# A change to a kernel

A Trainium2 kernel in raw Bass. Each change is traced through the code before it is run; then its result is given, and at the end why.

## The inputs

From the reference program:

~~~python
D_MODEL = 1024
BATCH = 1
SEQ = 1024
DEPTH = 1
HEAD_DIM = 64
D_ATTN = D_MODEL // 2
D_RWKV = D_MODEL - D_ATTN
N_Q_HEADS = D_ATTN // HEAD_DIM
N_KV_HEADS = max(1, N_Q_HEADS // 4)
Q_PER_KV = N_Q_HEADS // N_KV_HEADS
D_KV = N_KV_HEADS * HEAD_DIM
WINDOW = 128
BLOCK = 128
N_BUCKETS = 32
MAX_DISTANCE = 128
N_RWKV_HEADS = D_RWKV // HEAD_DIM
LORA_DECAY = 64
LORA_ICLR = 64
LORA_GATE = 128
RWKV_COLS = 3 * D_RWKV + LORA_DECAY + LORA_ICLR + LORA_GATE
RWKV_SPLITS = (D_RWKV, 2 * D_RWKV, 3 * D_RWKV, 3 * D_RWKV + LORA_DECAY, 3 * D_RWKV + LORA_DECAY + LORA_ICLR)
D_IN = D_ATTN + 2 * D_KV + RWKV_COLS
D_FF = 4 * D_MODEL
CONV_WIDTH = 3
NORM_EPS = 1e-6
GN_EPS = 64e-5
NEG_INF = -1e30
CHUNK = 64
D_MIX = D_MODEL
GLA_W = D_MIX // 2
GLA_HEADS = 4
GLA_DV = GLA_W // GLA_HEADS
GLA_DK = GLA_DV // 2
GLA_QK_W = GLA_HEADS * GLA_DK
GLA_GATE_RANK = 16
GLA_GATE_TAU = 16.0
HGRN_W = D_MIX // 4
HGRN_HEADS = 4
HGRN_DV = HGRN_W // HGRN_HEADS
HGRN_DK = 64
SB_HEADS = 4
def setup_inputs(seed=0):
    out = dict(first_inputs(seed))
    for name, value in second_inputs(seed + 1).items():
        if name != "x":
            out[name + "_2"] = value
    return out
def setup_inputs(seed=0):
    import zlib
    import numpy as np
    out = dict(_drawn_inputs(seed))
    spreads = {}
    factors = {'norm_mix_post': 3.331,
     'norm_ffn_pre': 3.561,
     'norm_ffn_post': 43.399,
     'sinks': 26.303,
     'ln_x_g': 3.662,
     'ln_x_b': 3.699,
     'conv_b': 3.426,
     'b_ada_2': 5.946,
     'w_gla_gate2_2': 3.281,
     'b_gla_gate_2': 8.0,
     'gla_norm_w_2': 72.068,
     'hgrn_norm_w_2': 96.241}
    for name, (base, spread) in spreads.items():
        noise = np.random.default_rng([zlib.crc32(name.encode()), seed]).standard_normal(out[name].shape)
        drawn = base * np.exp(spread * noise) if base else spread * noise
        out[name] = __import__('jax').numpy.asarray(drawn.astype(out[name].dtype))
    for name, factor in factors.items():
        out[name] = (out[name] * factor).astype(out[name].dtype)
    return out
~~~

## The kernel

This version passes the check below. Parts that the changes do not touch are left out, as marked.

~~~python
from contextlib import ExitStack, contextmanager
import numpy as np
import concourse.bass as bass
from concourse import mybir
ACT = mybir.ActivationFunctionType
ALU = mybir.AluOpType
F32 = mybir.dt.float32
F32R = mybir.dt.float32r
U32 = mybir.dt.uint32
AX_X = mybir.AxisListType.X
P = 128
T = 1024
D = 1024
KT = D // P
NB = T // P
RC = 64
# ... lines 17 to 25 left out
N_GATE2, N_CHAN2, N_TOK2 = 8, 13, 8
# ... lines 27 to 41 left out
class InOrder:
# ... lines 43 to 49 left out
    def wait_ge(self, sem, value):
        self.settle()
        self.eng.wait_ge(sem, value)
# ... lines 53 to 59 left out
    def Fori(self, lo, hi):
        self.settle()
        with self.eng.Fori(lo, hi) as i:
            yield i
            self.settle()
def build(nc, dr, stop=99):
    with ExitStack() as ctx:
        sems = {}
        def S(name):
            if name not in sems:
                sems[name] = ctx.enter_context(nc.semaphore(name))
            return sems[name]
        def at(name, shape, unit, dt=F32, off=0):
            return nc.alloc_sbuf_tensor_at(name, shape, dt, offset=BASE + int(unit * UNIT) + off)
        w_raw = at("w_raw", [P, 2, KT, P], 0)
        w_hi = at("w_hi", [P, 2, KT, P], 2, F32R)
        w_lo = at("w_lo", [P, 2, KT, P], 4, F32R)
        x_hi = at("x_hi", [P, KT, T], 6, F32R)
        x_lo = at("x_lo", [P, KT, T], 14, F32R)
# ... lines 79 to 83 left out
        def par(name, a=0, n=None, p0=0, p1=P):
            c, w = COL[name]
            return cst[p0:p1, c + a:c + a + (w - a if n is None else n)]
# ... lines 87 to 99 left out
        proj = at("proj", [P, 20, T], 22)
        raw = at("raw", [P, 2, T], 42)
# ... lines 102 to 113 left out
        kkn = at("kkn", [P, 4, T], 6)
        kka = at("kka", [P, 4, T], 10)
        cum = at("cum", [P, 4, T], 14)
        rk = at("rk", [P, 4, T], 18)
        smask = at("smask", [P, T], 46)
        ut = at("ut", [P, 2, T], 42)
        tt_ = at("tt_", [P, 2, T], 44)
# ... lines 121 to 138 left out
        o1 = proj[:, 6:10, :]
# ... lines 140 to 144 left out
        f_acc = at("f_acc", [P, KT, T], 38)
        cg = at("cg", [P, T], 46)
        cv = at("cv", [P, T], 47)
        gv = at("gv", [P, T], 48)
        x2 = at("x2", [P, KT, T], 22)
# ... lines 150 to 155 stand in the diff
        g5 = at("g5", [P, 2, T], 14)
        lbt = at("lbt", [P, 2, T], 16)
        pl = Places((10, 22), (43, 49))
        e7 = pl("e7", [P, 2, 7, 4, P])
        s_m = pl("s_m", [P, 2, 8, P])
# ... lines 161 to 182 left out
        ps = ctx.enter_context(nc.psum_tensor("ps", [P, 8, 512], F32))
        def pair(b):
            return ps[:, b:b + 2, :].rearrange("p a b -> p (a b)")
        def rs_of(n):
            return pair(4 + 2 * (n % 2))
        sm = {}
        for name, w in (("eps", 1), ("silu_c", 8), ("ada", 24), ("omka", 4), ("kn", 64), ("kinv", 64),
# ... lines 190 to 200 left out
        mix_src = [proj[:, k, :] for k in range(4)] + [o1[:, k, :] for k in range(4)]
# ... lines 202 to 206 left out
        def _(sp):
# ... lines 208 to 211 left out
            with sp.Fori(1, N_TILES // 2) as i:
                for u in range(2):
                    g = sp.snap(2 * i + u)
                    src = dr["wall"][bass.ds(g, 1)]
                    sp.wait_ge(S("w_split"), 2 * i + u - 1)
                    load(src, u).then_inc(S(f"w_in{u}"), 16)
# ... lines 218 to 221 left out
        def _(pool):
            def split(g, u, turn, first=False):
                pool.wait_ge(S(f"w_in{u}"), turn * 16)
                if not first:
                    pool.wait_ge(S("gemm_mm"), g - 1)
                nc.gpsimd.tensor_tensor(w_hi[:, u, :, :], w_raw[:, u, :, :],
                                        sm["one"].unsqueeze(2).to_broadcast([P, KT, P]), ALU.mult).then_inc(S("w_hi_done"), 1)
                pool.wait_ge(S("w_hi_done"), g + 1)
                nc.gpsimd.tensor_tensor(w_lo[:, u, :, :], w_raw[:, u, :, :], w_hi[:, u, :, :].bitcast(F32),
# ... lines 231 to 234 left out
            for u in range(2):
                split(u, u, 1, first=True)
            last = G_OUT2 + 1
            with pool.Fori(1, last // 2) as i:
# ... lines 239 to 241 left out
            def exponents(b, s, first=False):
                pool.wait_ge(S("blk_stage"), b + 1)
                if not first:
# ... lines 245 to 254 left out
            exponents(0, 0, first=True)
            exponents(1, 1)
            with pool.Fori(1, NB // 2) as i:
# ... lines 258 to 261 left out
            with pool.Fori((last + 2 + last % 2) // 2, N_TILES // 2) as i:
                for u in range(2):
                    split(2 * i + u, u, i + 1)
            for g in range(N_TILES // 2 * 2, N_TILES):
                split(g, g % 2, g // 2 + 1)
        @block.tensor
        def _(pe):
            mm = nc.tensor.matmul
# ... lines 270 to 297 stand in the diff
                    for h in range(2):
                        last = mm(rs_of(n)[:, h * 512:(h + 1) * 512], par("mean_all").to_broadcast([P, P]),
                                  pairs_of[n][:, j % 2, h * 512:(h + 1) * 512], start=(j == 0), stop=(j == 3),
                                  skip_group_check=True)
                    last.then_inc(S("norm_mm"), 1)
# ... lines 303 to 306 left out
            norm_sum(0)
            pe.wait_ge(S("bias_cp"), 1)
            gemm(0, 0, x_hi, x_lo, first=True, parts=0)
            gemm(1, 1, x_hi, x_lo, first=True)
# ... lines 311 to 323 stand in the diff
            if stop <= 1:
                return
            pe.wait_ge(S("gemm_evac"), 20)
            def scores(b, s, first=False):
                kb0 = 1 if first else 0
                pe.wait_ge(S("att_stage"), b + 1)
                for g in range(2):
                    if not first:
# ... lines 332 to 337 left out
            def attend(b, s, first=False, second=False, last_one=False):
                kb0 = 1 if first else 0
                if not last_one:
                    scores(b + 1, 1 - s)
                for g in range(2):
                    pe.wait_ge(S("att_p"), 2 * b + g + 1)
                    if not (first and g == 0):
                        pe.wait_ge(S("attT_cp"), 2 * b + g)
                    for kb in range(kb0, 2):
                        for m in range(4):
                            last = nc.tensor.transpose(ps[:, 4 + kb, m * P:(m + 1) * P],
                                                       sc[:, g, m, kb * P:(kb + 1) * P], par("ident"))
                    last.then_inc(S("attT_mm"), 1)
                for g in range(2):
                    pe.wait_ge(S("attT_cp"), 2 * b + g + 1)
                    if first and g == 0:
                        pe.wait_ge(S("ada_done"), 1)
                    elif not (first or second) and g == 0:
                        pe.wait_ge(S("att_out"), 2 * b - 2)
# ... lines 357 to 360 left out
            scores(0, 0, first=True)
            attend(0, 0, first=True)
            attend(1, 1, second=True)
            with pe.Fori(1, NB // 2 - 1) as i:
                for s in range(2):
                    attend(2 * i + s, s)
            attend(NB - 2, 0)
# ... lines 368 to 376 stand in the diff
                    t = slice(h * 512, (h + 1) * 512)
# ... lines 378 to 388 stand in the diff
                        c = (m * NB + t) * 2 + h
# ... lines 390 to 400 stand in the diff
            five = {n: pe.alloc_register(f"five{n}") for n in range(1, 6)}
            with pe.Fori(0, 8) as i:
                for n, r in two.items():
                    pe.reg_mov(r, 2 * i + n)
# ... lines 405 to 407 left out
                for s in range(2):
                    hold(S("ch_prep"), two[s + 1])
                    z = 4 * s
                    for m, q in H2:
# ... lines 412 to 414 left out
                        mm(ps[q, z + 2, 256 + m * 64:256 + m * 64 + 64], b_ch[q, s, m, :], par("ident")[q, q],
                           start=True, stop=True)
                        mm(ps[q, z + 3, m * 64:m * 64 + 64], v_ch[q, s, m, :], par("ident")[q, q], start=True, stop=True)
                        last = mm(ps[q, z + 3, 256 + m * 64:256 + m * 64 + 64], k_ch[q, s, m, :], par("ident")[q, q],
# ... lines 419 to 467 left out
            for m in range(4):
# ... lines 469 to 475 left out
                for t in range(NB):
                    last = mm(ps[:, 4, (m * NB + t) * 2:(m * NB + t) * 2 + 2], osq[:, m % 2, t * P:(t + 1) * P],
# ... lines 478 to 482 left out
            for m in range(4):
                if m:
                    pe.wait_ge(S("of_done"), m)
                spread(sm["kinv"], m, 0)
                for h in range(2):
                    t = slice(h * 512, (h + 1) * 512)
                    mm(ps[:, 2 + h, :], par("halves"), rk2[:, m, t], start=True, stop=True)
                    last = mm(ps[:, 5 + h, :], par("w_gate", m * P, P), proj[:, 19, t], start=True, stop=True)
# ... lines 491 to 493 left out
            gemm(G_OUT, 0, x_hi, x_lo, parts=8)
            gemm(G_OUT + 1, 1, x_hi, x_lo)
            with pe.Fori(G_OUT // 2 + 1, G_FFN // 2) as i:
                for u in range(2):
                    gemm(2 * i + u, u, x_hi, x_lo)
            norm_sum(1)
            norm_sum(2)
            with pe.Fori(0, FFN_GROUPS) as gr:
                with pe.Fori(0, GROUP) as j:
                    g = pe.snap(G_FFN + 3 * GROUP * gr + 2 * j)
                    for u in range(2):
                        gemm(g + u, u, x_hi, x_lo, parts=None if u else 16)
                with pe.Fori(0, GROUP // 2) as j:
                    g = pe.snap(G_FFN + 3 * GROUP * gr + 2 * GROUP + 2 * j)
                    pe.wait_ge(S("f_lo_done"), 8 * gr + 8)
                    for u in range(2):
                        gemm(g + u, u, f_hi, f_lo)
# ... lines 511 to 514 left out
            gemm(G_IN2, 0, x_hi, x_lo, parts=24)
            gemm(G_IN2 + 1, 1, x_hi, x_lo)
            with pe.Fori(G_IN2 // 2 + 1, (G_IN2 + N_GATE2 + N_CHAN2 - 1) // 2) as i:
                for u in range(2):
                    gemm(2 * i + u, u, x_hi, x_lo)
# ... lines 520 to 528 stand in the diff
                    last = mm(ps[:, 2 * m + h, :], par("w_gla2", m * P, P, 0, 16), proj2[0:16, 8, h * 512:(h + 1) * 512],
                              start=True, stop=True)
                last.then_inc(S("gla_mm"), 1)
            pe.wait_ge(S("lsig"), 4)
            pe.sem_inc(S("lev_mm"), 2)
            pe.sem_inc(S("ds2_mm"), 1)
            def gla_block(b, s, last=False):
                if not last:
                    pe.wait_ge(S("kh_done"), b + 1)
                    pe.wait_ge(S("khT_cp"), b + 1)
                    for m in range(4):
                        i_ = nc.tensor.transpose(ps[:, 6, m * P:(m + 1) * P], kh[:, m, :], par("ident"))
                    i_.then_inc(S("khT_mm"), 1)
                for l in range(8):
# ... lines 543 to 546 left out
                    for h in range(8):
                        q = slice(64 * (h % 2), 64 * (h % 2) + 64)
# ... lines 549 to 555 left out
                    if l == 4 and not last:
                        pe.wait_ge(S("khT_cp"), b + 2)
                        pe.wait_ge(S("st2_upd"), b + 1)
                        for h in range(4):
                            q = slice(64 * (h % 2), 64 * (h % 2) + 64)
# ... lines 561 to 568 left out
                for h in range(4):
                    o = ps[:, 4 + h % 2, (h // 2) * P:(h // 2 + 1) * P]
                    q = slice(64 * (h % 2), 64 * (h % 2) + 64)
                    mm(o, v_b[:, s, h, :], s_m[:, s, 4 * (h % 2) + h // 2, :], start=True, stop=False)
                    mm(o, st2[q, (h // 2) * P:(h // 2 + 1) * P], qe[q, s, h // 2, :], start=False, stop=True)
                for h in range(4):
                    q = slice(64 * (h % 2), 64 * (h % 2) + 64)
# ... lines 576 to 582 left out
            with pe.Fori(1, NB // 2 - 1) as i:
                for s in range(2):
                    gla_block(2 * i + s, s)
            gla_block(NB - 2, 0)
            gla_block(NB - 1, 1, last=True)
# ... lines 588 to 635 left out
            for k in range(6):
                if k >= 2:
                    pe.wait_ge(S("hn_out"), k - 1)
                spread(hn_r, k, 2 + 2 * (k % 2)).then_inc(S("hn_bc"), 1)
            if stop <= 5:
                return
            g0 = G_OUT2
            gemm(g0, g0 % 2, x_hi, x_lo, parts=32)
            gemm(g0 + 1, (g0 + 1) % 2, x_hi, x_lo)
            with pe.Fori(1, 4) as i:
                for u in range(2):
                    gemm(2 * i + (g0 + u), (g0 + u) % 2, x_hi, x_lo)
            norm_sum(5)
        @block.scalar
        def _(eng):
            act = InOrder(eng)
            fn = act.op(nc.scalar.activation)
            def copy(out, in_):
                return fn(out, in_, ACT.Copy)
            def take(sem, value):
                act.wait_ge(sem, value)
                copy(sm["took"], sm["one"])
            def norm(n, src, ready):
                for k in range(KT):
# ... lines 660 to 662 left out
                    fn(sq_of[n][:, k % 2, :], src(k), ACT.Square).then_inc(S("norm_sq"), 1)
                act.wait_ge(S("norm_mm"), 4 * n + 4)
                fn(rs_of(n), rs_of(n), ACT.Sqrt, bias=sm["eps"]).then_inc(S("norm_root"), 1)
            def high(n, src, sem):
                for k in range(KT):
                    if sem:
                        act.wait_ge(S(sem), 8 * n + k + 1)
                    copy(x_hi[:, k, :], src(k)).then_inc(S("x_hi_done"), 1)
# ... lines 671 to 681 left out
            fn(sm["silu_c"], par("c"), ACT.Silu).then_inc(S("c_silu"), 1)
            norm(0, lambda k: x_in[:, k, :], lambda k: act.wait_ge(S(f"x_in{k // 4}"), 16))
            act.wait_ge(S("bias_mm"), 1)
            copy(bias_row[0:8, :], ps[0:8, 0, 0:384]).then_inc(S("bias_cp"), 1)
# ... lines 686 to 689 left out
                .then_inc(S("bias_in"), 16)
            high(0, lambda k: nrm_a[:, k % 2, :], "h_done")
            for n in range(ADA_RING, 2 * ADA_RING):
                ada_load(n)
            for g in range(6):
# ... lines 695 to 701 stand in the diff
            with act.Fori(4, 10) as i:
                for u in range(2):
                    act.wait_ge(S("gemm_mm"), 2 * i + u + 1)
                    act.wait_ge(S("shift_done"), 2 * i + u - 7)
                    copy(raw[:, u, :], pair(2 * u)).then_inc(S("gemm_evac"), 1)
# ... lines 707 to 709 left out
            act.dma_start(smask[:, :], dr["scan"][:, 0:T]).then_inc(S("smask_in"), 16)
            def stage(b, s, first=False):
                if first:
                    copy(q_st[:, s, :, :], proj[:, 0:4, 0:P])
                    copy(k_st[:, s, P:], proj[:, 4, 0:P])
                    copy(v_st[:, s, 1, :], proj[:, 5, 0:P]).then_inc(S("att_stage"), 1)
                else:
                    q0 = b * P
                    copy(q_st[:, s, :, :], proj[:, 0:4, bass.ds(q0, P)])
                    copy(k_st[:, s, :], proj[:, 4, bass.ds(q0 - P, 2 * P)])
                    copy(v_st[:, s, :, :].rearrange("p a c -> p (a c)"),
                         proj[:, 5, bass.ds(q0 - P, 2 * P)]).then_inc(S("att_stage"), 1)
            def attend(b, s, first=False, last=False):
                if not last:
                    stage(b + 1, 1 - s)
                k0 = P if first else 0
                for g in range(2):
                    act.wait_ge(S("att_max"), 2 * b + g + 1)
                    for m in range(4):
                        fn(sc[:, g, m, k0:], sc[:, g, m, k0:], ACT.Exp, bias=sm["nm"][:, 4 * g + m:4 * g + m + 1],
                           accum_out=sm["den"][:, 4 * g + m:4 * g + m + 1])
                    fn(sm["es"][:, 4 * g:4 * g + 4], sm["es"][:, 4 * g:4 * g + 4], ACT.Exp).then_inc(S("att_exp"), 1)
                for g in range(2):
                    act.wait_ge(S("attT_mm"), 2 * b + g + 1)
                    if first:
                        copy(pT[:, g, 1, :], ps[:, 5, :]).then_inc(S("attT_cp"), 1)
                    else:
                        copy(pT[:, g, :, :], ps[:, 4:6, :]).then_inc(S("attT_cp"), 1)
                for g in range(2):
                    take(S("av_mm"), 2 * b + g + 1)
                    q = slice(64 * g, 64 * g + 64)
                    dst = proj[q, 0:4, 0:P] if first else proj[q, 0:4, bass.ds(b * P, P)]
                    copy(dst, ps[q, 6 + s, :].rearrange("p (m t) -> p m t", t=P)).then_inc(S("att_out"), 1)
            act.wait_ge(S("gemm_evac"), 20)
            stage(0, 0, first=True)
            attend(0, 0, first=True)
            attend(1, 1)
            with act.Fori(1, NB // 2 - 1) as i:
                for s in range(2):
                    attend(2 * i + s, s)
            attend(NB - 2, 0)
            attend(NB - 1, 1, last=True)
# ... lines 752 to 771 stand in the diff
            act.dma_start(rmask[:, :], dr["rmask"]).then_inc(S("rmask_in"), 16)
            act.sem_inc(S("o_cp"), 1)
            def prepare(c, s):
                t = bass.ds(c * RC, RC)
                fn(e_neg[:, s, :, 1:], cum[:, :, t], ACT.Exp, scale=-DECAY)
                fn(e_pos[:, s, :, :], cum[:, :, t], ACT.Exp, scale=DECAY)
                copy(v_ch[:, s, :, :], proj[:, 14:18, t]).then_inc(S("ch_exp"), 1)
            def chunk_pair(i, last=False):
                for s in range(2):
                    act.wait_ge(S("ch_mm"), 2 * i + s + 1)
                    copy(vk_tok[:, s, :, :, :], ps[:, 4 * s + 3, :].rearrange("p (x m c) -> p x m c", x=2, m=4))\
                        .then_inc(S("ch_tok"), 1)
                for l in range(5):
                    for s in range(2):
                        act.wait_ge(S(f"y_mm{s}"), 5 * i + l + 1)
                        copy(y_sb[:, s, :, :], ps[:, 4 * s, 0:256]).then_inc(S(f"y_cp{s}"), 1)
                for s in range(2):
                    c = 2 * i + s
                    act.wait_ge(S("rhs_mm"), c + 1)
                    copy(rhs[:, :, :], ps[:, 6, 0:256]).then_inc(S("rhs_cp"), 1)
# ... lines 792 to 795 left out
                    copy(o1[:, :, bass.ds(c * RC, RC)], ps[:, 7, 0:256].rearrange("p (m t) -> p m t", t=RC))\
# ... lines 797 to 803 left out
            with act.Fori(0, 7) as i:
# ... lines 805 to 808 left out
            for m in range(4):
# ... lines 810 to 812 left out
                fn(osq[:, m % 2, :], pair(2 * (m % 2)), ACT.Square).then_inc(S("gn_sq"), 1)
            act.wait_ge(S("gn_var"), 1)
            fn(sm["kinv"], sm["kn"], ACT.Sqrt).then_inc(S("gn_rstd"), 1)
# ... lines 816 to 818 left out
            for k in range(KT):
                copy(x_hi[:, k, :], mix_src[k]).then_inc(S("x_hi_done"), 1)
            act.wait_ge(S("x_lo_done"), 16)
            act.dma_start(x1[:, :, :], dr["xT"].rearrange("p (k t) -> p k t", t=T)).then_inc(S("x_again"), 16)
            def y1_tile(k):
                g = G_OUT + k
                act.wait_ge(S("gemm_mm"), g + 1)
                copy(y1[:, k, :], pair(2 * (g % 2))).then_inc(S("gemm_evac"), 1)
# ... lines 827 to 832 left out
            with act.Fori(0, FFN_GROUPS) as gr:
                with act.Fori(0, GROUP) as j:
                    p = act.snap(GROUP * gr + j)
                    g = act.snap(G_FFN + 3 * GROUP * gr + 2 * j)
                    for u, dst in enumerate((cg, cv)):
# ... lines 838 to 840 left out
                        fn(dst[:, :], pair(2 * u), ACT.Identity, bias=par("conv_b")[:, bass.ds(col, 1)],
                           scale=par("conv_w")[:, bass.ds(128 + col, 1)]).then_inc(S("conv_a"), 1)
                    act.wait_ge(S("gemm_evac"), g + 1)
                    fn(cg[:, :], cg[:, :], ACT.Gelu_apprx_tanh).then_inc(S("gelu"), 1)
                    act.wait_ge(S("prod"), p + 2)
                    copy(f_hi[:, bass.ds(j, 1), :], gv[:, :].unsqueeze(1)).then_inc(S("f_hi_done"), 1)
            act.wait_ge(S("gemm_mm"), G_IN2)
            act.dma_start(x2[:, :, :], x1_dram.rearrange("p (k t) -> p k t", t=T)).then_inc(S("x1_back"), 16)
            act.wait_ge(S("gemm_evac"), G_IN2)
# ... lines 850 to 856 left out
            for k in range(N_GATE2):
# ... lines 858 to 861 left out
                fn(gate_st[:, k % 2, :], pair(2 * (g % 2)), ACT.Silu).then_inc(S("gemm_evac"), 1)
                act.wait_ge(S("gemm_evac"), g + 1)
                act.dma_start(gate_dram[k], gate_st[:, k % 2, :]).then_inc(S(f"gate_out{k % 2}"), 16)
            for k in range(N_CHAN2):
                g = G_IN2 + N_GATE2 + k
                act.wait_ge(S("gemm_mm"), g + 1)
                if k in (0, 1, 9, 10):
                    i_ = fn(proj2[:, k, :], pair(2 * (g % 2)), ACT.Copy, scale=SCALE)
# ... lines 870 to 879 stand in the diff
            act.wait_ge(S("lb_d"), 1)
            eng.preload_act_table_set("natural_log_exp_and_others")
            fn(sm["lb_e"], sm["lb_d"], ACT.Exp).then_inc(S("lb_e"), 1)
            for m in range(4):
                if m < 2:
                    act.wait_ge(S("gla_mm"), 2)
                    src, b_ = pair(2 * m), par("b_gla", m, 1)
                else:
                    act.wait_ge(S("gemm_evac"), G_OUT2)
                    src, b_ = proj2[:, 4 + m, :], 0.0
                if m >= 2:
                    act.wait_ge(S("lsig"), m - 1)
                fn(g4[:, m % 2, :], src, ACT.Abs, bias=b_)
                fn(g4[:, m % 2, :], g4[:, m % 2, :], ACT.Exp, scale=-1.0)
                fn(g4[:, m % 2, :], g4[:, m % 2, :], ACT.Ln, bias=1.0).then_inc(S("ls_ln"), 1)
                if m >= 2:
                    fn(lbt[:, m % 2, :], src, ACT.Exp, scale=-1.0).then_inc(S("lbt_exp"), 1)
                    act.wait_ge(S("lbt_min"), m - 1)
                    fn(lbt[:, m % 2, :], lbt[:, m % 2, :], ACT.Ln, bias=1.0, scale=sm["lb"][:, m - 2:m - 1])\
                        .then_inc(S("lbt_ln"), 1)
                    act.wait_ge(S("fb_read"), m - 1)
                    fn(src, src, ACT.Sigmoid, scale=-1.0).then_inc(S("kb_sig"), 1)
# ... lines 902 to 906 left out
            def stage(b, s):
                t = bass.ds(b * P, P)
                copy(c_b[:, s, :, :], c4[:, :, t])
                copy(k_b[:, s, :, :], proj2[:, 4:8, t])
                copy(q_b[:, s, :, :], proj2[:, 0:4, t])
                copy(v_b[:, s, :, :], v2[:, 0:6, :, :].rearrange("p j t c -> p j (t c)")[:, :, t]).then_inc(S("blk_stage"), 1)
            def exponentials(b, s, early=False):
                act.wait_ge(S("d_done"), 15 * b + 1)
                fn(e_end[:, :, :], e_end[:, :, :], ACT.Exp)
                fn(qe[:, s, :, :], c_b[:, s, :, :], ACT.Exp).then_inc(S("e_done"), 1)
                for l in range(7):
                    act.wait_ge(S("d_done"), 15 * b + 2 * l + 3)
                    fn(e7[:, s, l, :, :], e7[:, s, l, :, :], ACT.Exp).then_inc(S("e_done"), 1)
                if not early:
                    act.wait_ge(S("st2_upd"), b)
                fn(sm["ecl"][:, 4 * s:4 * s + 4].unsqueeze(2), c_b[:, s, :, P - 1:P], ACT.Exp).then_inc(S("ecl_done"), 1)
            def gla_block(b, s, first=False, last=False):
                if not last:
                    stage(b + 1, 1 - s)
                    act.wait_ge(S("khT_mm"), b + 1)
                    copy(kh[:, :, :], ps[:, 6, :].rearrange("p (m c) -> p m c", c=P)).then_inc(S("khT_cp"), 1)
                    exponentials(b + 1, 1 - s, early=first)
                t = bass.ds(b * P, P)
                take(S("o2_mm"), b + 1)
                for h in range(2):
                    q = slice(64 * h, 64 * h + 64)
                    copy(proj2[:, 0:4, :].rearrange("p (m h) t -> p m h t", h=2)[:, :, h, t],
                         ps[:, 4 + h, 0:256].rearrange("p (m t) -> p m t", t=P))
                    i_ = copy(proj2[q, 4:6, t], ps[q, 4 + h, 256:].rearrange("p (m t) -> p m t", t=P))
# ... lines 936 to 938 left out
            gla_block(0, 0, first=True)
# ... lines 940 to 948 left out
            def soft(n):
# ... lines 950 to 957 left out
                fn(a, a, ACT.Ln, bias=1.0).then_inc(S("sb_ln"), 1)
            def take_out(h):
                act.wait_ge(S("sb_pv"), NB * (h + 1))
                q = slice(64 * (h % 2), 64 * (h % 2) + 64)
                copy(proj2[q, 9 + h // 2, :], pair(4 + 2 * (h // 2))[q, :]).then_inc(S("oc2_cp"), 1)
            soft(0)
            soft(1)
            for n, (h, b) in enumerate(steps):
# ... lines 966 to 968 left out
                fn(wts[:, n % 2, b * P:], pair(2 * (n % 2))[:, b * P:], ACT.Exp).then_inc(S("sb_w"), 1)
# ... lines 970 to 974 left out
            for k in range(6):
# ... lines 976 to 979 left out
                fn(sq_h[:, k % 2, :], proj2[:, k, :], ACT.Square).then_inc(S("hn_sq"), 1)
            act.wait_ge(S("hn_var"), 1)
            fn(hn_r[:, :], hn_v[:, :], ACT.Sqrt).then_inc(S("hn_rstd"), 1)
# ... lines 983 to 987 left out
            for k in range(KT):
                act.wait_ge(S("gate_used"), k + 1)
                copy(x_hi[:, k, :], o_a[k]).then_inc(S("x_hi_done"), 1)
            if stop <= 5:
                return
            act.wait_ge(S("x_lo_done"), 40)
            act.dma_start(x3[:, :, :], x2_dram.rearrange("p (k t) -> p k t", t=T)).then_inc(S("x2_back"), 16)
            def y2_tile(k):
                g = G_OUT2 + k
                act.wait_ge(S("gemm_mm"), g + 1)
                copy(y2[:, k, :], pair(2 * (g % 2))).then_inc(S("gemm_evac"), 1)
# ... lines 999 to 1005 left out
        def _(eng):
# ... lines 1007 to 1009 left out
            vcopy, memset, reciprocal, scan, reduce_max, copy_pred = (dve.op(f) for f in (
# ... lines 1011 to 1015 left out
            def norm_pair(n, j):
# ... lines 1017 to 1019 left out
                tt(pairs_of[n][:, j % 2, :], sq_of[n][:, 0, :], sq_of[n][:, 1, :], ALU.add).then_inc(S("norm_pair"), 1)
# ... lines 1021 to 1023 left out
            def low(n, k, src):
                dve.wait_ge(S("x_hi_done"), 8 * n + k + 1)
                tt(x_lo[:, k, :], src, x_hi[:, k, :].bitcast(F32), ALU.subtract).then_inc(S("x_lo_done"), 1)
# ... lines 1027 to 1038 left out
            def modulation(n):
# ... lines 1040 to 1044 left out
                else:
                    i_ = stt(acc, w, sm["silu_c"][:, k:k + 1], acc, ALU.mult, ALU.add)
# ... lines 1047 to 1054 left out
            tt(sm["ada"], ps[:, 7, 0:24], par("b_ada"), ALU.add)
            ts(sm["ada"][:, 8:16], sm["ada"][:, 8:16], 1.0, None, ALU.add).then_inc(S("ada_done"), 1)
            def shift(g, j, s):
                dve.wait_ge(S("gemm_evac"), g + 1)
                tt(dif[:, s, 1:], raw[:, s, 0:T - 1], raw[:, s, 1:], ALU.subtract)
                ts(dif[:, s, 0:1], raw[:, s, 0:1], -1.0, None, ALU.mult)
                if isinstance(j, int):
                    out, mix = proj[:, 6 + j, :], par("shift_mix", j, 1)
                else:
                    out, mix = proj[:, 6:20, :][:, bass.ds(j, 1), :].rearrange("p o t -> p (o t)"), \
                        par("shift_mix")[:, bass.ds(j, 1)]
                stt(out, dif[:, s, :], mix, raw[:, s, :], ALU.mult, ALU.add).then_inc(S("shift_done"), 1)
            shift(6, 0, 0)
            shift(7, 1, 1)
            with dve.Fori(1, 7) as i:
# ... lines 1070 to 1074 left out
            def attend(b, s, first=False):
                k0 = P if first else 0
                n = 2 * P - k0
                for g in range(2):
                    h4 = slice(4 * g, 4 * g + 4)
                    dve.wait_ge(S("att_mm"), 2 * b + g + 1)
                    if not first:
                        dve.wait_ge(S("attT_mm"), 2 * b + g - 1)
                    for x in range(2):
                        i_ = stt(sc[:, g, 2 * x:2 * x + 2, k0:],
                                 ps[:, 2 * g + x, :].rearrange("p (m k) -> p m k", k=256)[:, :, k0:], SCALE,
                                 bias[:, 4 * g + 2 * x:4 * g + 2 * x + 2, k0:], ALU.mult, ALU.add)
# ... lines 1087 to 1092 left out
                for g in range(2):
                    h4 = slice(4 * g, 4 * g + 4)
                    dve.wait_ge(S("att_exp"), 2 * b + g + 1)
                    tt(sm["rec"][:, h4], sm["den"][:, h4], sm["es"][:, h4], ALU.add)
# ... lines 1097 to 1100 left out
            attend(0, 0, first=True)
            attend(1, 1)
            with dve.Fori(1, 4) as i:
                for s in range(2):
                    attend(2 * i + s, s)
# ... lines 1106 to 1124 stand in the diff
                    .then_inc(S("rk_done"), 1)
            dve.wait_ge(S("rk_done"), 4)
            dve.wait_ge(S("rmask_in"), 16)
            memset(e_neg[:, :, :, 0:1], 1.0)
            memset(st[:, 0, :, :], 0.0).then_inc(S("st_upd"), 1)
# ... lines 1130 to 1132 left out
            def prepare(c, s):
                t = bass.ds(c * RC, RC)
                dve.wait_ge(S("ch_exp"), c + 1)
                stt(ar[:, s, :, 0, :], kkn[:, :, t], -1.0, e_neg[:, s, :, 0:RC], ALU.mult, ALU.mult)
                tt(ar[:, s, :, 1, :], proj[:, 6:10, t], e_neg[:, s, :, 1:], ALU.mult)
                tt(b_ch[:, s, :, :], kka[:, :, t], e_pos[:, s, :, :], ALU.mult)
                tt(k_ch[:, s, :, :], proj[:, 10:14, t], e_pos[:, s, :, :], ALU.mult).then_inc(S("ch_prep"), 1)
            def level_part(s, l):
                tt(lvl[:, s, l, :, :], m1[:, s, :, 0:RC], rm(2 + l), ALU.mult)
            def mask_first(i, s):
# ... lines 1143 to 1145 left out
                tt(xx[:, s, 0, :, :], xx[:, s, 0, :, :], rm(7), ALU.add)
                tt(xx[:, s, 1, :, :], m1[:, s, :, 0:RC], rm(1), ALU.mult)
                tt(xx[:, s, 1, :, :], xx[:, s, 1, :, :], rm(7), ALU.add)
# ... lines 1149 to 1155 left out
            def chunk_pair(i, last=False):
# ... lines 1157 to 1159 left out
                for l in range(5):
                    for s in range(2):
                        dve.wait_ge(S(f"x_mm{s}"), 5 * i + l + 1)
                        lo = 0 if l < 4 else 1
                        tt(xx[:, s, lo:, :, :], xx[:, s, lo:, :, :],
                           ps[:, 4 * s, 256 * lo:].rearrange("p (x m c) -> p x m c", m=4, c=RC), ALU.add)\
# ... lines 1166 to 1168 left out
                for s in range(2):
# ... lines 1170 to 1176 left out
                    tt(st[:, 1 - s, :, :], st[:, s, :, :], ps[:, 6, 0:256].rearrange("p (m c) -> p m c", c=RC),
                          ALU.add)
# ... lines 1179 to 1187 left out
            for m in range(4):
                dve.wait_ge(S("gn_sq"), m + 1)
                vcopy(o1[:, m, :], pair(2 * (m % 2))).then_inc(S("oc_done"), 1)
# ... lines 1191 to 1194 left out
            for m in range(4):
# ... lines 1196 to 1199 left out
                tt(o1[:, m, :], o1[:, m, :], pair(5), ALU.mult).then_inc(S("of_done"), 1)
# ... lines 1201 to 1208 left out
            for k in range(KT):
                stt(nrm_a[:, k % 2, :], y1[:, k, :], par("g_mix_post", k, 1), rs_of(1), ALU.mult, ALU.mult)
                tt(x1[:, k, :], x1[:, k, :], nrm_a[:, k % 2, :], ALU.add).then_inc(S("x1_done"), 1)
# ... lines 1212 to 1217 left out
            with dve.Fori(0, FFN_GROUPS) as gr:
                with dve.Fori(0, GROUP) as j:
                    p = dve.snap(GROUP * gr + j)
                    g = dve.snap(G_FFN + 3 * GROUP * gr + 2 * j)
                    for u, dst in enumerate((cg, cv)):
# ... lines 1223 to 1226 left out
                        stt(dst[:, 2:], pair(2 * u)[:, 0:T - 2], par("conv_w")[:, bass.ds(col, 1)], dst[:, 2:],
                            ALU.mult, ALU.add).then_inc(S("gemm_evac"), 1)
                    dve.wait_ge(S("gelu"), p + 1)
                    dve.wait_ge(S("gemm_evac"), g + 2)
# ... lines 1231 to 1234 left out
                with dve.Fori(0, GROUP // 2) as j:
                    g = dve.snap(G_FFN + 3 * GROUP * gr + 2 * GROUP + 2 * j)
                    for u in range(2):
# ... lines 1238 to 1240 left out
                        tt(f, f, pair(2 * u), ALU.add).then_inc(S("gemm_evac"), 1)
# ... lines 1242 to 1245 left out
            for k in range(KT):
                stt(nrm_b[:, k % 2, :], f_acc[:, k, :], par("g_ffn_post", k, 1), rs_of(3), ALU.mult, ALU.mult)
                tt(x2[:, k, :], x2[:, k, :], nrm_b[:, k % 2, :], ALU.add).then_inc(S("x2_done"), 1)
# ... lines 1249 to 1262 left out
            for m in range(4):
                dve.wait_ge(S("ls_ln"), m + 1)
                if m < 2:
                    src, b_ = pair(2 * m), par("b_gla", m, 1)
                else:
                    src, b_ = proj2[:, 4 + m, :], 0.0
# ... lines 1269 to 1370 left out
            for k in range(KT):
                if k < 6:
# ... lines 1373 to 1377 left out
                    src = o_a[k]
                else:
                    src = proj2[:, 9 + k - 6, :]
                dve.wait_ge(S(f"gate_back{k % 2}"), 16 * (k // 2 + 1))
                tt(o_a[k], src, gate_in[:, k % 2, :], ALU.mult).then_inc(S("gate_used"), 1)
# ... lines 1383 to 1387 left out
            for k in range(KT):
                dve.wait_ge(S("gemm_evac"), G_OUT2 + k + 1)
# ... lines 1390 to 1396 left out
def kernel(**inputs):
# ... lines 1398 to 1442 left out
    values = dict(
# ... lines 1444 to 1452 left out
        ident=np.eye(P, dtype=np.float32), halves=half, center=np.eye(P, dtype=np.float32) - half / 64,
# ... lines 1454 to 1471 left out
    scan = np.concatenate([np.tile((np.arange(T) % w != 0).astype(np.float32), (P, 1)) for w in (RC, P)], 1)
# ... lines 1473 to 1477 left out
    dr = {k: nc.dram_tensor(k, v.shape, mybir.dt.from_np(v.dtype), kind="ExternalInput").ap() for k, v in arrays.items()}
    dr["out"] = nc.dram_tensor("out", (P, KT * T), F32, kind="ExternalOutput").ap()
# ... lines 1480 to 1482 left out
~~~

## The check

Each version is built for the chip and then run in the instruction-level simulator with its race detector on. The run must end, and the outputs must be finite and agree with the reference within bounds. A version can fail by a data race, a semaphore race, a deadlock, NaN or inf, wrong values, a read of memory that it has not written, or a refusal by the build. The simulator fills memory that was never written with NaN and refuses most reads of bytes that still belong to an earlier tile.

## Change 1, to the kernel above

~~~diff
--- before.py
+++ after.py
@@ -150,6 +150,7 @@
         proj2 = at("proj2", [P, N_CHAN2, T], 22)
         v2 = at("v2", [P, 8, NB, P], 35)
         gate_st = at("gate_st", [P, 2, T], 43)
+        to_turn = at("to_turn", [P, 2, T], 45)
         c4 = at("c4", [P, 4, T], 6)
         smask2 = at("smask2", [P, T], 10)
         g4 = at("g4", [P, 2, T], 12)
@@ -270,28 +271,24 @@
             def hold(sem, value):
                 pe.wait_ge(S("cst_in"), 16)
                 pe.wait_ge(sem, value)
-            def gemm(g, u, hi, lo, by_token=False, first=False, parts=None):
+            def gemm(g, u, hi, lo, first=False, parts=None):
                 pe.wait_ge(S("w_split"), g + 1)
                 if not first:
                     pe.wait_ge(S("gemm_evac"), g - 1)
-                if by_token:
-                    for t in range(NB):
-                        for k in range(KT):
-                            blk = slice(t * P, (t + 1) * P)
-                            out = ps[:, 2 * u + t // 4, (t % 4) * P:(t % 4 + 1) * P]
-                            mm(out, hi[:, k, blk], w_hi[:, u, k, :], start=(k == 0), stop=False)
-                            mm(out, hi[:, k, blk], w_lo[:, u, k, :], start=False, stop=False)
-                            last = mm(out, lo[:, k, blk], w_hi[:, u, k, :], start=False, stop=(k == KT - 1))
-                else:
-                    for k in range(KT):
-                        if parts is not None:
-                            pe.wait_ge(S("x_lo_done"), parts + k + 1)
-                        for w, x in ((w_hi, hi), (w_hi, lo), (w_lo, hi)):
-                            for h in range(2):
-                                last = mm(ps[:, 2 * u + h, :], w[:, u, k, :], x[:, k, h * 512:(h + 1) * 512],
-                                          start=(k == 0 and w is w_hi and x is hi),
-                                          stop=(k == KT - 1 and w is w_lo))
+                for k in range(KT):
+                    if parts is not None:
+                        pe.wait_ge(S("x_lo_done"), parts + k + 1)
+                    for w, x in ((w_hi, hi), (w_hi, lo), (w_lo, hi)):
+                        for h in range(2):
+                            last = mm(ps[:, 2 * u + h, :], w[:, u, k, :], x[:, k, h * 512:(h + 1) * 512],
+                                      start=(k == 0 and w is w_hi and x is hi),
+                                      stop=(k == KT - 1 and w is w_lo))
                 last.then_inc(S("gemm_mm"), 1)
+            def turn(src, b0):
+                for t in range(NB):
+                    last = nc.tensor.transpose(ps[:, b0 + t // 4, (t % 4) * P:(t % 4 + 1) * P],
+                                               src[:, t * P:(t + 1) * P], par("ident"))
+                last.then_inc(S("turn_mm"), 1)
             def norm_sum(n):
                 for j in range(KT // 2):
                     pe.wait_ge(S("norm_pair"), 4 * n + j + 1)
@@ -311,13 +308,15 @@
             gemm(2, 0, x_hi, x_lo)
             gemm(3, 1, x_hi, x_lo)
             gemm(4, 0, x_hi, x_lo)
-            gemm(5, 1, x_hi, x_lo, by_token=True)
+            gemm(5, 1, x_hi, x_lo)
             pe.wait_ge(S("one"), 1)
             pe.wait_ge(S("ada_acc"), ADA_N)
             for j in range(ADA_N):
                 last = mm(ps[:, 7, j:j + 1], ada_acc[:, j // KT, (j % KT) * P:(j % KT + 1) * P], sm["one"],
                           start=True, stop=True)
             last.then_inc(S("ada_mm"), 1)
+            pe.wait_ge(S("gemm_evac"), 6)
+            turn(raw[:, 1, :], 4)
             with pe.Fori(3, 10) as i:
                 for u in range(2):
                     gemm(2 * i + u, u, x_hi, x_lo)
@@ -368,9 +367,7 @@
             attend(NB - 1, 1, last_one=True)
             if stop <= 2:
                 return
-            pe.wait_ge(S("lora_act"), 1)
-            pe.wait_ge(S("att_out"), 16)
-            for m in range(4):
+            def low_rank(m):
                 if m:
                     pe.wait_ge(S("lora_sig"), m)
                 for h in range(2):
@@ -378,11 +375,16 @@
                     mm(ps[:, h, :], par("w_lora", m * P, P, 0, 64), proj[0:64, 18, t], start=True, stop=True)
                     last = mm(ps[:, 2 + h, :], par("w_lora", m * P, P, 64, P), proj[64:P, 18, t], start=True, stop=True)
                 last.then_inc(S("lora_mm"), 1)
+            pe.wait_ge(S("att_out"), 16)
+            for m in range(4):
                 pe.wait_ge(S("kn_sq"), m + 1)
                 for t in range(NB):
                     last = mm(ps[:, 4, (m * NB + t) * 2:(m * NB + t) * 2 + 2], tt_[:, m % 2, t * P:(t + 1) * P],
                               par("halves")[:, 0:P:64], start=True, stop=True)
                 last.then_inc(S("kn_mm"), 1)
+                if m == 1:
+                    pe.wait_ge(S("lora_act"), 1)
+                    low_rank(0)
             def spread(src, m, b0):
                 for t in range(NB):
                     for h in range(2):
@@ -390,11 +392,14 @@
                         last = mm(ps[64 * h:64 * h + 64, b0 + t // 4, (t % 4) * P:(t % 4 + 1) * P],
                                   src[:, c:c + 1].to_broadcast([P, 64]), par("ident"), start=True, stop=True)
                 return last
+            low_rank(1)
             pe.wait_ge(S("kinv"), 1)
             for m in range(4):
-                if m >= 2:
-                    pe.wait_ge(S("kkn_done"), m - 1)
-                spread(sm["kinv"], m, 2 * (m % 2)).then_inc(S("kinv_bc"), 1)
+                if m:
+                    pe.wait_ge(S("kkn_done"), m)
+                spread(sm["kinv"], m, 5).then_inc(S("kinv_bc"), 1)
+                if m < 2:
+                    low_rank(m + 2)
             pe.wait_ge(S("kkn_done"), 4)
             H2 = [(m, slice(64 * h, 64 * h + 64)) for m in range(4) for h in range(2)]
             two = {n: pe.alloc_register(f"two{n}") for n in (1, 2, 3)}
@@ -520,9 +525,23 @@
             g = G_IN2 + N_GATE2 + N_CHAN2 - 1
             gemm(g, g % 2, x_hi, x_lo)
             g0 = g + 1
-            with pe.Fori(0, N_TOK2 // 2) as i:
+            def turn2(n, u, first=False):
+                pe.wait_ge(S("gemm_evac"), n + (g0 + 1))
+                if not first:
+                    pe.wait_ge(S("turn_cp"), n)
+                turn(to_turn[:, u, :], 4 + 2 * u)
+            gemm(g0, g0 % 2, x_hi, x_lo)
+            gemm(g0 + 1, (g0 + 1) % 2, x_hi, x_lo)
+            turn2(0, 0, first=True)
+            gemm(g0 + 2, g0 % 2, x_hi, x_lo)
+            turn2(1, 1, first=True)
+            with pe.Fori(1, N_TOK2 // 2 - 1) as i:
                 for u in range(2):
-                    gemm(2 * i + (g0 + u), (g0 + u) % 2, x_hi, x_lo, by_token=True)
+                    gemm(2 * i + (g0 + 1 + u), (g0 + 1 + u) % 2, x_hi, x_lo)
+                    turn2(2 * i + u, u)
+            gemm(g0 + N_TOK2 - 1, (g0 + 1) % 2, x_hi, x_lo)
+            for n in (N_TOK2 - 2, N_TOK2 - 1):
+                turn2(n, n % 2)
             pe.wait_ge(S("gemm_evac"), G_OUT2)
             for m in range(2):
                 for h in range(2):
@@ -695,7 +714,9 @@
                 for n in range(2 * ADA_RING + 3 * g, min(2 * ADA_RING + 3 * g + 3, ADA_N)):
                     ada_load(n)
                 act.wait_ge(S("gemm_mm"), g + 1)
-                copy(proj[:, g, :], pair(2 * (g % 2))).then_inc(S("gemm_evac"), 1)
+                copy(proj[:, g, :] if g < 5 else raw[:, 1, :], pair(2 * (g % 2))).then_inc(S("gemm_evac"), 1)
+            act.wait_ge(S("turn_mm"), 1)
+            copy(proj[:, 5, :], pair(4)).then_inc(S("turn_cp"), 1)
             for g in (6, 7):
                 act.wait_ge(S("gemm_mm"), g + 1)
                 copy(raw[:, g % 2, :], pair(2 * (g % 2))).then_inc(S("gemm_evac"), 1)
@@ -752,20 +773,28 @@
             if stop <= 2:
                 return
             act.wait_ge(S("shift_done"), 14)
-            fn(proj[0:64, 18, :], proj[0:64, 18, :], ACT.Tanh)
-            fn(proj[:, 19, :], proj[:, 19, :], ACT.Sigmoid).then_inc(S("lora_act"), 1)
-            for m in range(4):
+            def key_squares(m):
+                act.wait_ge(S("kk_done"), m + 1)
+                if m >= 2:
+                    act.wait_ge(S("kn_mm"), m - 1)
+                fn(tt_[:, m % 2, :], kkn[:, m, :], ACT.Square).then_inc(S("kn_sq"), 1)
+            def rates(m):
                 act.wait_ge(S("lora_mm"), m + 1)
                 if m >= 2:
                     act.wait_ge(S("cum_done"), m - 1)
                 fn(ut[:, m % 2, :], pair(0), ACT.Sigmoid, bias=par("w0", m, 1))
                 fn(kka[:, m, :], pair(2), ACT.Sigmoid, bias=par("a0", m, 1)).then_inc(S("lora_sig"), 1)
-                act.wait_ge(S("kk_done"), m + 1)
-                if m >= 2:
-                    act.wait_ge(S("kn_mm"), m - 1)
-                fn(tt_[:, m % 2, :], kkn[:, m, :], ACT.Square).then_inc(S("kn_sq"), 1)
+            key_squares(0)
+            key_squares(1)
+            fn(proj[0:64, 18, :], proj[0:64, 18, :], ACT.Tanh)
+            fn(proj[:, 19, :], proj[:, 19, :], ACT.Sigmoid).then_inc(S("lora_act"), 1)
+            key_squares(2)
+            key_squares(3)
+            rates(0)
             act.wait_ge(S("kn_mm"), 4)
             fn(sm["kn"], ps[:, 4, 0:64], ACT.Sqrt).then_inc(S("kn_sqrt"), 1)
+            for m in range(1, 4):
+                rates(m)
             act.wait_ge(S("rk_done"), 4)
             act.dma_start(rk_dram, rk[:, :, :].rearrange("p m t -> p (m t)")).then_inc(S("rk_out"), 16)
             act.wait_ge(S("rk_out"), 16)
@@ -870,10 +899,16 @@
                 else:
                     i_ = fn(proj2[:, k, :], pair(2 * (g % 2)), ACT.Silu if k in (2, 3) else ACT.Copy)
                 i_.then_inc(S("gemm_evac"), 1)
+            def turned(n):
+                act.wait_ge(S("turn_mm"), n + 2)
+                copy(v2[:, n, :, :].rearrange("p t c -> p (t c)"), pair(4 + 2 * (n % 2))).then_inc(S("turn_cp"), 1)
             for k in range(N_TOK2):
                 g = G_IN2 + N_GATE2 + N_CHAN2 + k
                 act.wait_ge(S("gemm_mm"), g + 1)
-                copy(v2[:, k, :, :].rearrange("p t c -> p (t c)"), pair(2 * (g % 2))).then_inc(S("gemm_evac"), 1)
+                copy(to_turn[:, k % 2, :], pair(2 * (g % 2))).then_inc(S("gemm_evac"), 1)
+                if k:
+                    turned(k - 1)
+            turned(N_TOK2 - 1)
             act.wait_ge(S("x_lo_done"), 32)
             act.wait_ge(S("gemm_mm"), G_OUT2)
             act.dma_start(smask2[:, :], dr["scan"][:, T:2 * T]).then_inc(S("smask2_in"), 16)
@@ -1106,19 +1141,19 @@
             if stop <= 2:
                 return
             dve.wait_ge(S("smask_in"), 16)
+            dve.wait_ge(S("att_out"), 16)
             for m in range(4):
-                dve.wait_ge(S("lora_sig"), m + 1)
-                scan(cum[:, m, :], smask[:, :], ut[:, m % 2, :], 0.0, ALU.mult, ALU.add)\
-                    .then_inc(S("cum_done"), 1)
                 ts(kkn[:, m, :], proj[:, 10 + m, :], par("k_k", m, 1), None, ALU.mult).then_inc(S("kk_done"), 1)
             dve.wait_ge(S("kn_sqrt"), 1)
             ts(sm["kn"], sm["kn"], 1e-12, None, ALU.max)
             reciprocal(sm["kinv"], sm["kn"]).then_inc(S("kinv"), 1)
             for m in range(4):
+                dve.wait_ge(S("lora_sig"), m + 1)
+                scan(cum[:, m, :], smask[:, :], ut[:, m % 2, :], 0.0, ALU.mult, ALU.add).then_inc(S("cum_done"), 1)
                 ts(tt_[:, m % 2, :], kka[:, m, :], par("k_a", m, 1), sm["omka"][:, m:m + 1], ALU.mult, ALU.add)
                 tt(proj[:, 10 + m, :], proj[:, 10 + m, :], tt_[:, m % 2, :], ALU.mult)
                 dve.wait_ge(S("kinv_bc"), m + 1)
-                tt(kkn[:, m, :], kkn[:, m, :], pair(2 * (m % 2)), ALU.mult).then_inc(S("kkn_done"), 1)
+                tt(kkn[:, m, :], kkn[:, m, :], pair(5), ALU.mult).then_inc(S("kkn_done"), 1)
                 dve.wait_ge(S("kkn_done"), m + 1)
                 tt(kka[:, m, :], kka[:, m, :], kkn[:, m, :], ALU.mult)
                 stt(rk[:, m, :], proj[:, 6 + m, :], par("r_k", m, 1), proj[:, 10 + m, :], ALU.mult, ALU.mult)\
~~~

### Trace

1. Hunks in order.
- `to_turn` is added at unit 45, `[P, 2, T]`, so units 45 and 46.
- PE `gemm` loses `by_token`. `turn(src, b0)` adds eight transposes into banks b0, b0+1 and increments `turn_mm`.
- Gemm 5 becomes channel-major, then `turn(raw[:, 1, :], 4)`.
- The low-rank matmuls become `low_rank(m)` in banks 0 to 3. They are interleaved with the key norms (bank 4) and the spreads, which move to banks 5, 6.
- The last eight input gemms of layer two are followed by `turn2`, banks 4 to 7, with `turn_cp`.
- ACT: tile 5 goes to `raw[:, 1]`, then to `proj[:, 5]`. `key_squares` and `rates` are split. `to_turn` and `turned` are added.
- DVE: a wait on `att_out` 16 is added, the scan moves into the second loop, and `pair(5)` is read.

2. Does the transpose give the old layout? The old product put `hi[:, k, blk].T @ w` at columns t*128, that is [token, channel]. The new one transposes [channel, 128 tokens] to the same columns, with bank b0 + t//4. The three product terms stay the same. The operands are fp32 SBUF in and fp32 PSUM out, the form already used on `kh`. The layout matches for `proj[:, 5]` and for `v2`.

3. Layer one, banks 4 and 5. `rs_of(0)` lives there and DVE reads it to form h. Gemm 0 with `parts=0` waits `x_lo_done` up to 8, which follows those reads, so the PE is past them. The ada matmuls use bank 7 only. The next user is attention. Its scores wait for `att_stage`, which ACT increments after `copy(proj[:, 5, :], pair(4))`, so that read is finished first.

4. Layer one, `raw[:, 1]`. ACT writes it after `gemm_mm` 6. The PE waits `gemm_evac` 6 before reading. ACT waits `turn_mm` 1 before tile 7 rewrites it. Could this cycle? The PE first waits `ada_acc`. ACT issues its ada loads for g up to 5 ahead of the tile 5 copy, and tile 6 already needed the PE past `ada_acc`. No new edge closes a loop.

5. What else may sit at unit 43 when tile 5 arrives? The write used to come only after `ada_mm` had been issued, at tile 7. Now it can run while `ada_acc` and its ring are live. The addresses of these are in lines left out. x_in and the norm temporaries are dead by then, since all of `x_lo_done` 8 has passed. The ada buffers remain an unseen risk; no printed line shows an overlap.

6. Key norms. DVE waits `att_out` 16, writes `kkn` m and increments `kk_done`. The removed `lora_sig` wait used to carry the end of attention, and the new wait carries it directly. ACT squares 0 and 1 into `tt_`, after `kk_done` 1 and 2. `tt_[:, 0]` is reused for m=2 after `kn_mm` 1, and `tt_[:, 1]` for m=3 after `kn_mm` 2.

7. Trace the three queues. PE: `kn_sq` 1, 2, giving `kn_mm` 2. It then waits `lora_act` 1, which ACT issues after its two squares, and gives `lora_mm` 1. PE m=2 needs `kn_sq` 3, which needs only `kk_done` 3 and `kn_mm` 1. After `kn_mm` 4, `low_rank(1)` waits `lora_sig` 1, from `rates(0)`, which needs `lora_mm` 1. ACT then takes the root of bank 4 and DVE gives `kinv`.

8. Second loop. Spread 0 goes to banks 5, 6, whose attention data was read before `att_out` 16. `low_rank(2)` waits `lora_sig` 2 from `rates(1)` (`lora_mm` 2). DVE m=0 scans after `lora_sig` 1 and multiplies after `kinv_bc` 1, giving `kkn_done` 1. PE m=1 waits that before reusing banks 5, 6. `low_rank(3)` waits `lora_sig` 3; `rates(2)` needs `lora_mm` 3 and `cum_done` 1, both reached. `rates(3)` needs `cum_done` 2, from the m=1 scan, which precedes the `kinv_bc` 2 wait. PE m=2, 3 wait `kkn_done` 2, 3. Every wait is reached.

9. Is a bank shared by two engines? ACT reads 0 to 3 under `lora_mm`, and the PE rewrites them after `lora_sig`. Bank 4 is read by the Sqrt after `kn_mm` 4, with no later PE write until the chunks. DVE reads `pair(5)` under `kinv_bc` and `kkn_done`. The chunks wait `kkn_done` 4, behind DVE's `lora_sig` 4 and `kn_sqrt`. Bank by bank the order holds, as the Trainium skill's PSUM page asks of a guard.

10. Other bytes there: `ut[:, m % 2]` is rewritten for m=2, 3 after `cum_done` 1, 2. DVE's own `tt_` writes follow `kn_sqrt`, hence `kn_mm` 4, so no PE read remains. `kkn` in place also comes after all four squares. `kka` m is read after the `lora_sig` m+1 wait.

11. Layer two parity. `gemm(G_IN2, 0)` makes G_IN2 even, so g0 = G_IN2 + 21 is odd. Gemms g0, g0+1, g0+2 use buffers 1, 0, 1. Loop i=1 gives g0+3 in buffer 0 and g0+4 in buffer 1; i=2 gives g0+5 and g0+6; the tail g0+7 uses 0. All eight appear once, and `pair(2 * (g % 2))` agrees on ACT.

12. Counts. `turn_mm` and `turn_cp` enter at 1. Turn n raises `turn_mm` to n+2, matching `turned(n)`. Turn n reuses the banks of n-2, and `turned(n-2)` brings `turn_cp` to n, which is what `turn2` waits for. `gemm_evac` n+g0+1 means tile g0+n is in `to_turn[:, n % 2]`; for n=7 that is g0+8 = G_OUT2.

13. `to_turn` reuse: ACT writes slot k%2 at k after `turned(k-2)`, run at k-1. For k=2, `turn_mm` 2 was seen. Deadlock? ACT k=1 evacuates g0+1, then waits turn 0; the PE issues it after gemm g0+1, needing only `gemm_evac` g0+1. At n=2 the PE needs evac g0+3 and `turn_cp` 2, both given by k=2 or earlier. At the end, turn 7 needs `turn_cp` 7 from `turned(5)`, run at k=6.

14. Bytes of `to_turn`: unit 45 is `f_acc[:, 7]` and 46 is `cg`, both dead before `x_lo_done` 32, which these gemms follow. `gate_st` ends at 45. `Places` tiles may reuse 43 to 49, but DVE's `ls_ln` wait and the `blk_stage` waits follow `turned(7)` in ACT order. Banks 4 to 7 held `rs_of` of norms read before `x_lo_done` 32.

15. `gemm_evac` G_OUT2 no longer means `v2[:, 7]` is written. ACT's own `stage` reads `v2` later in its order. The PE's next writes after that wait go to banks 0 to 3, and the blocks in 4 to 7 wait `lsig` 4, past `turned(7)`. The `v2` reads by the stick-breaking part are in lines left out, but lie after those blocks.

16. Weighing: no fault follows from the printed lines. The riskiest new access is the early write of `raw[:, 1]`; its reuse is closed by `act.wait_ge(S("turn_mm"), 1)`, while its overlap with ada buffers stays unseen. Should it fail, a data race at unit 43 is likeliest. The version is expected to pass.

Verdict before the run: it passes the check (chance of passing: 77 in 100).

### Result

The version passed the check.

## Why change 1 passed

A near version failed with a data race:

~~~text
RaceCondition: Single-core race (core 0)
WRITE(kkn_75) without proper synchronization with prior op READ(sc_70) which is PE instruction #1200, but this WRITE is only synchronized with PE instructions through #1195.
Prior Instruction I-1047 :  PE Matmult out=[dt.float32@ps_set+2560:[[4096, 128], [1, 128]]] in=[dt.float32@cst_56_set+384:[[2445, 128], [1, 128]], dt.float32@sc_70_set+128:[[2048, 128], [1, 128]]] start_tensor_calc=True stop_tensor_calc=True is_transpose=True tile_size=(128, 128) tile_position=(0, 0) 
[cut]
~~~

From that version to this one:

~~~diff
--- before.py
+++ after.py
@@ -1142,4 +1142,5 @@
                 return
             dve.wait_ge(S("smask_in"), 16)
+            dve.wait_ge(S("att_out"), 16)
             for m in range(4):
                 ts(kkn[:, m, :], proj[:, 10 + m, :], par("k_k", m, 1), None, ALU.mult).then_inc(S("kk_done"), 1)
~~~

The change starts `ts(kkn[:, m, :], ...)` much earlier. In the kernel before the change each of these writes followed `dve.wait_ge(S("lora_sig"), m + 1)`. That count came from ACT after `lora_mm`, and the PE issued those matmuls only after `pe.wait_ge(S("att_out"), 16)`, so it carried the end of attention. The change moves the `lora_sig` wait to a later loop.

DVE's own attention code waits at most `attT_mm` 14, at b = 7, g = 1. It never sees the transposes of the last block. The near version's message names this pair: WRITE(kkn_75) against READ(sc_70), PE #1200, with DVE synchronized only through #1195. The printed operand, bank 5 (2560 / 512) with `sc` offset 128, is the g = 0, kb = 1, m = 0 transpose, likely that of block 7.

The only differing line, `dve.wait_ge(S("att_out"), 16)`, closes it. Eight blocks give two increments each. The last ones follow ACT's `take(S("av_mm"), 2 * b + g + 1)`, after the PE consumed the transposed probabilities, which followed its reads of `sc`. The deciding rule, that a write over another engine's read needs a wait reaching that read, comes from the message; the Trainium skill's overview likewise says engines are ordered only by semaphores.

The trace in hindsight. Step 6 decided it: "The removed lora_sig wait used to carry the end of attention, and the new wait carries it directly." It did not name the overlap of `kkn` with `sc`, which the near message supplies. Step 16 ranked the early `raw[:, 1]` write as riskiest, while the fault shown by the near run was at `kkn`.



Steps 5 and 15 rested on left-out lines: the ada buffers' addresses and the later `v2` reads. The pass shows that the checker found no race at either; it settles nothing about the chip.

To carry over. When a wait moves to a later loop so that a write can start earlier, list what that wait carried indirectly, including the last reads of an aliased buffer by another engine, and find the line that now orders the write after them.
